# A change to a kernel

A Trainium2 kernel in Tile. Each change is traced through the code before it is run; then its result is given, and at the end why.

## The inputs

From the reference program:

~~~python
D_MODEL = 1024
BATCH = 1
SEQ = 512
DEPTH = 1
N_HEADS_A = 8
HEAD_DIM_A = 64
N_IDX_HEADS = 16
IDX_DIM = 64
TOPK_MAX = 256
N_HEADS_B = 8
QK_NOPE_DIM = 64
QK_ROPE_DIM = 32
V_DIM_B = 64
Q_LORA = 384
KV_LORA = 256
D_MIX = N_HEADS_A * HEAD_DIM_A + N_HEADS_B * V_DIM_B
D_FF = 2816
ROPE_THETA = 10000.0
EPS = 1e-6
Q_BLOCK = 128
PROJ_SIZES = (
    N_HEADS_A * HEAD_DIM_A,
    HEAD_DIM_A,
    HEAD_DIM_A,
    N_IDX_HEADS * IDX_DIM,
    IDX_DIM,
    N_IDX_HEADS,
    Q_LORA,
    KV_LORA,
    QK_ROPE_DIM,
)
D_PROJ = sum(PROJ_SIZES)
CTX_LEN = 256
GRID_W = 64
D_CONV = 1024
CONV_W = 3
N_Q_HEADS = 8
N_KV_HEADS = 2
HEAD_DIM = 128
GROUP = N_Q_HEADS // N_KV_HEADS
N_MOD = 9
Q_W = N_Q_HEADS * HEAD_DIM
KV_W = N_KV_HEADS * HEAD_DIM
PIECE_WIDTHS = (D_CONV, D_CONV, D_CONV, Q_W, KV_W, KV_W, 2 * D_MODEL)
D_IN = int(sum(PIECE_WIDTHS))
SPLITS = tuple(int(s) for s in np.cumsum(PIECE_WIDTHS)[:-1])
_drawn_inputs = setup_inputs
def setup_inputs(seed=0):
    out = dict(first_inputs(seed))
    for name, value in second_inputs(seed + 1).items():
        if name != "x":
            out[name + "_2"] = value
    return out
def setup_inputs(seed=0):
    import zlib
    import numpy as np
    out = dict(_drawn_inputs(seed))
    spreads = {}
    factors = {'g_q_lat': 5.279,
     'g_kv_lat': 3.717,
     'ctx_2': 8.0,
     'c_ctx_2': 3.475,
     'b_mod_2': 2.702,
     'norm1_g_2': 3.57,
     'norm3_g_2': 3.589,
     'q_norm_g_2': 8.0,
     'k_norm_g_2': 8.0}
    for name, (base, spread) in spreads.items():
        noise = np.random.default_rng([zlib.crc32(name.encode()), seed]).standard_normal(out[name].shape)
        drawn = base * np.exp(spread * noise) if base else spread * noise
        out[name] = __import__('jax').numpy.asarray(drawn.astype(out[name].dtype))
    for name, factor in factors.items():
        out[name] = (out[name] * factor).astype(out[name].dtype)
    return out
~~~

## The kernel

This version passes the check below. Parts that the changes do not touch are left out, as marked.

~~~python
import numpy as np
import concourse.bass as bass
import concourse.bacc as bacc
import concourse.tile as tile
from concourse import mybir
from concourse.bass_utils import run_bass_kernel_spmd
F32 = mybir.dt.float32
F32R = mybir.dt.float32r
AF = mybir.ActivationFunctionType
OP = mybir.AluOpType
AX = mybir.AxisListType
PS = bass.MemoryType.PSUM
D = 1024
S = 512
C = 256
KT = 8
FF = 22
EPS = 1e-6
NEG = -1e30
LOW = -3e38
GONE = -3.4e38
THETA = 10000.0
CH = 8
PARTS1 = [11, 11]
PARTS2 = [8, 7, 7]
VEC = {}
_n = 0
for _name, _w in (("g_ffn1", 8), ("g_mix", 8), ("g_ffn2", 8), ("g_final", 8), ("norm1", 8),
                  ("norm2", 8), ("norm3", 8), ("final", 8), ("b_mod", 72), ("conv0", 8),
                  ("conv1", 8), ("conv2", 8), ("q_lat", 3), ("kv_lat", 2), ("qA", 1), ("qB", 1),
                  ("kA", 1), ("kB", 1)):
    VEC[_name] = _n
    _n += _w
NVEC = _n
TABLES = ["ca", "sa", "ck", "sk", "cb", "sb", "cx", "sx"]
def tables():
    def ang(pos, dim_exp):
        inv = (THETA ** (-dim_exp)).astype(np.float32)
        return (pos.astype(np.float32)[None, :] * inv[:, None]).astype(np.float32)
    def cs(a):
        a = a.astype(np.float64)
        return np.cos(a).astype(np.float32), np.sin(a).astype(np.float32)
    pos = np.arange(S)
    a64 = ang(pos, np.arange(0, 64, 2) / 64.0)
    a32 = ang(pos, np.arange(0, 32, 2) / 32.0)
    inv = np.arange(32) / 32.0
    ax = np.concatenate([ang(pos // 64, inv), ang(pos % 64, inv)])
    k = np.concatenate([a64, a64, a32, np.zeros((48, S), np.float32)])
    out = []
    for a in (np.tile(a64, (4, 1)), k, np.tile(a32, (8, 1)), np.tile(ax, (2, 1))):
        out += list(cs(a))
    return np.ascontiguousarray(np.stack(out))
def blocks(w):
    k, f = w.shape
    return w.reshape(k // 128, 128, f // 128, 128).transpose(2, 0, 1, 3)
def pack(i):
    out = []
    n = [0]
    def add(b):
        b = b.reshape(-1, 128, 128)
        out.append(b)
        n[0] += len(b)
    def align(m):
        r = -n[0] % m
        if r:
            add(np.zeros((r, 128, 128), np.float32))
    def cols(w, idx):
        idx = np.asarray(idx)
        g = w[:, np.maximum(idx, 0)]
        if (idx < 0).any():
            g = np.where(idx >= 0, g, np.float32(0))
        return g
    def ffn(gate, up, down, parts, twice=False):
        g, u, d = blocks(gate), blocks(up), blocks(down)
        f0 = 0
        for n, p in enumerate(parts):
            f = f0
            if n == 0:
                for _ in range(2 if twice else 1):
                    add(np.stack([g[0], u[0], g[1], u[1]], 1))
                f = 2
            for f in range(f, f0 + p):
                add(g[f])
                add(u[f])
            for _ in range(2 if twice and n == len(parts) - 1 else 1):
                for m in range(KT):
                    add(d[m, f0:f0 + p])
            f0 += p
        align(CH)
    R = lambda a, m: list(range(a, a + m))
    ffn(i["w1_gate"][0], i["w1_up"][0], i["w1_down"][0], PARTS1)
    w = i["w_in"][0]
    qa, ka, va, qi, ki, wi, cq, ckv, kr = [int(v) for v in np.cumsum([0, 512, 64, 64, 1024, 64, 16, 384, 256])]
    for e in range(2):
        add(blocks(cols(w, R(ki + 32 * e, 32) + R(ka + 32 * e, 32) + R(kr + 16 * e, 16)
                        + ([-1] * 16 if e else R(wi, 16)) + R(va + 32 * e, 32))))
    def pairs(base, m):
        for p in range(m):
            for e in range(2):
                add(blocks(cols(w, sum([R(base + 64 * (4 * p + h) + 32 * e, 32) for h in range(4)], []))))
    pairs(qi, 4)
    add(blocks(w[:, cq:cq + 384]))
    add(blocks(w[:, ckv:ckv + 256]))
    wi_ = i["w_in"][0]
    def qaproj(p, e):
        add(blocks(cols(wi_, sum([R(qa + 64 * (4 * p + h) + 32 * e, 32) for h in range(4)], []))))
    qaproj(0, 0)
    w = i["w_uq"][0]
    for e in range(2):
        add(blocks(cols(w, sum([R(96 * h + 64 + 16 * e, 16) for h in range(8)], []))))
    qaproj(0, 1)
    wkv = i["w_ukv"][0]
    d = blocks(i["w_out"][0])
    def mla(p):
        add(blocks(cols(w, R(96 * 2 * p, 64) + R(96 * (2 * p + 1), 64))))
        add(blocks(cols(wkv, R(128 * 2 * p, 64) + R(128 * (2 * p + 1), 64))))
        if p % 2 == 0:
            align(2)
            add(blocks(cols(wkv, sum([R(128 * (2 * p + h) + 64, 64) for h in range(4)], []))).transpose(1, 0, 2, 3))
    def wout(h, m):
        add(d[m, 4 * h:4 * h + 4])
    for t in ORDER1:
        {"mla": mla, "wout": wout, "qa": qaproj}[t[1]](*t[2:])
    align(CH)
    ffn(i["w2_gate"][0], i["w2_up"][0], i["w2_down"][0], PARTS1)
    w = i["ffn1_w_in_2"][0]
    ffn(w[:, :2816], w[:, 2816:], i["ffn1_w_out_2"][0], PARTS2, True)
    w = i["w_in_2"][0]
    q0, k0, v0, g0 = 3072, 4096, 4352, 4608
    def half(base, e):
        return sum([R(base + 128 * h + 64 * a + 32 * e, 32) for h in range(2) for a in range(2)], [])
    for _ in range(2):
        for e in range(2):
            add(blocks(cols(w, half(k0, e))))
        add(blocks(w[:, v0:v0 + 256]).transpose(1, 0, 2, 3))
    wb = blocks(w)
    for what, m, e in ORDER2:
        if what == "conv":
            add(wb[(8, 16, 0)[e] + m])
        else:
            add(blocks(cols(w, half(q0 + 256 * m, e))))
    bc, ba = blocks(i["w_branch_conv_2"][0]), blocks(i["w_branch_attn_2"][0])
    gt = g0 // 128
    for m in range(KT):
        add(wb[gt + m])
        add(bc[m])
        add(wb[gt + 8 + m])
        add(ba[m])
    add(blocks(i["w_out_2"][0]))
    w = i["ffn2_w_in_2"][0]
    ffn(w[:, :2816], w[:, 2816:], i["ffn2_w_out_2"][0], PARTS1)
    align(CH)
    a = np.concatenate(out)
    return np.ascontiguousarray(a.reshape(-1, CH, 128, 128).transpose(0, 2, 1, 3)).reshape(-1, 128, CH * 128)
ORDER1 = [(-1, "mla", 0), (-1, "qa", 1, 0), (-1, "qa", 1, 1), (0, "mla", 1), (1, "mla", 2), (2, "mla", 3)]
ORDER1 += [(10 + _m, "wout", 1, _m) for _m in range(8)] + [(99, "wout", 0, _m) for _m in range(8)]
ORDER2 = [("q", _p, _e) for _p in range(4) for _e in range(2)] + [("conv", _m, _e) for _m in range(8) for _e in range(3)]
def host(i):
    f = lambda a: np.asarray(a)
    i = {k: f(v) for k, v in i.items()}
    col = lambda a: a.reshape(-1, 128).T
    vec = np.zeros((128, NVEC), np.float32)
    def put(name, a):
        a = np.asarray(a)
        vec[:, VEC[name]:VEC[name] + a.shape[1]] = a
    for name, key in (("g_ffn1", "g_ffn1"), ("g_mix", "g_mix"), ("g_ffn2", "g_ffn2"), ("norm1", "norm1_g_2"),
                      ("norm2", "norm2_g_2"), ("norm3", "norm3_g_2"), ("b_mod", "b_mod_2"),
                      ("q_lat", "g_q_lat"), ("kv_lat", "g_kv_lat")):
        put(name, col(i[key][0]))
    put("g_final", col(i["g_final"]))
    put("final", col(i["final_g_2"]))
    for j in range(3):
        put(f"conv{j}", col(i["conv_w_2"][0, j]))
    for n in "qk":
        g = i[f"{n}_norm_g_2"][0].reshape(2, 2, 32)
        for e, c in ((0, "A"), (1, "B")):
            put(n + c, np.tile(g[:, e].reshape(64), 2)[:, None])
    return {
        "xT": np.ascontiguousarray(i["x"][0].T).reshape(KT, 128, S),
        "ctxT": np.ascontiguousarray(i["ctx_2"][0].T.reshape(4, 2, 128, C).transpose(0, 2, 1, 3)).reshape(4, 128, 2 * C),
        "W": pack(i),
        "wmod": np.ascontiguousarray(i["w_mod_2"][0].T.reshape(72, 128, 2, 512).transpose(0, 2, 1, 3)),
        "cc": np.ascontiguousarray(np.broadcast_to(
            np.stack([i["c_2"][0], i["c_ctx_2"]]).reshape(2, 2, 1, 512), (2, 2, 128, 512))),
        "vec": vec,
        "tab": tables(),
    }
def build(nc, tc, a, o, stop=None):
    from contextlib import ExitStack
    with ExitStack() as es:
        pool = lambda name, bufs, **kw: es.enter_context(tc.tile_pool(name=name, bufs=bufs, **kw))
        P = dict(c=pool("consts", 1), sm=pool("small", 6), w=pool("weights", 3), a=pool("attn", 24),
                 s=pool("slots", 58), p=pool("psum", 8, space=PS),
                 d=pool("dram", 8, space=bass.MemoryType.DRAM))
        with tc.manual_schedule(engines={mybir.EngineType.PE, mybir.EngineType.SP}):
            body(nc, tc, a, o, P, stop)
def body(nc, tc, a, o, P, stop):
    V, A, G, T, Y = nc.vector, nc.scalar, nc.gpsimd, nc.tensor, nc.sync
    cp = P["c"]
    def f32(t):
        return t.bitcast(F32)
    def slot(name, dt=F32):
        return P["s"].tile([128, 512], dt, name=name, tag="s")
    def aslot(name, dt=F32):
        return P["a"].tile([128, 512], dt, name=name, tag="a")
    def psum(name):
        return P["p"].tile([128, 512], F32, name=name, tag="p")
    def small(name, w=1):
        return P["sm"].tile([128, w], F32, name=name)
    st = {"n": 0, "lo": V}
    nch = a["W"].shape[0]
    def dma(dst, src):
        Y.dma_start(dst, src)
    raw, conv_ = {}, {}
    def parts(c):
        n = 2 if c == 0 else 1
        return [slice(i * CH * 128 // n, (i + 1) * CH * 128 // n) for i in range(n)]
    def wload(c):
        if c < nch:
            raw[c] = P["w"].tile([128, CH * 128], F32, name="wraw")
            for r in parts(c):
                dma(raw[c][:, r], a["W"][c][:, r])
    def wsplit(c):
        if c < nch:
            w = raw.pop(c)
            hi = P["w"].tile([128, CH * 128], F32R, name="whi")
            lo = P["w"].tile([128, CH * 128], F32R, name="wlo")
            for r in parts(c):
                A.activation(hi[:, r], w[:, r], AF.Copy)
                st["lo"].tensor_tensor(lo[:, r], w[:, r], f32(hi[:, r]), op=OP.subtract)
            conv_[c] = hi, lo
    def take(n):
        got = []
        for _ in range(n):
            b = st["n"]
            st["n"] += 1
            if b % CH == 0:
                c = b // CH
                conv_.pop(c - 1, None)
                wload(c + 3)
                for i in {0: (0, 1), 1: (2, 3)}.get(c, (c + 2,)):
                    wsplit(i)
            j = b % CH
            got.append(tuple(t[:, 128 * j:128 * j + 128] for t in conv_[b // CH]))
        return got
    def take_wide(n):
        b = st["n"]
        assert b % n == 0 and CH % n == 0
        take(n)
        j = b % CH
        return tuple(t[:, 128 * j:128 * (j + n)] for t in conv_[b // CH])
    def align(n):
        st["n"] += -st["n"] % n
    def mm1(p, w, act, first, last):
        (wh, wl), (h, l) = w, act
        T.matmul(p, wh, h, start=first, stop=False)
        T.matmul(p, wh, l, start=False, stop=False)
        T.matmul(p, wl, h, start=False, stop=last)
    def mm(p, ws, acts):
        n = len(acts)
        for k in range(n):
            mm1(p, ws[k], acts[k], k == 0, k == n - 1)
    def split(src, alloc=slot, lo=None, n=512, name="sp"):
        h = alloc(name + "h", F32R)
        l = alloc(name + "l", F32R)
        A.activation(h[:, :n], src, AF.Copy)
        (lo or V).tensor_tensor(l[:, :n], src, f32(h[:, :n]), op=OP.subtract)
        return h, l
    vec = cp.tile([128, NVEC], F32, name="vec")
    vc = lambda name, k=0: vec[:, VEC[name] + k:VEC[name] + k + 1]
    vcs = lambda name, w=8: vec[:, VEC[name]:VEC[name] + w]
    ones = cp.tile([128, 1], F32, name="ones")
    V.memset(ones, 1.0)
    A.activation(cp.tile([128, 1], F32, name="silu_table"), ones, AF.Silu)
    x = [slot("x")]
    dma(x[0], a["xT"][0])
    dma(vec, a["vec"])
    wload(0)
    def x_load(k):
        if k < KT:
            x.append(slot("x"))
            dma(x[k], a["xT"][k])
    x_load(1)
    wload(1)
    ident = cp.tile([128, 128], F32, name="ident")
    V.memset(ident, 1.0)
    G.affine_select(out=ident, in_=ident, pattern=[[1, 128]], compare_op=OP.is_equal, fill=0.0, base=0,
                    channel_multiplier=-1)
    identr = cp.tile([128, 128], F32R, name="identr")
    V.tensor_copy(identr, ident)
    half2 = cp.tile([128, 2], F32, name="half2")
    V.memset(half2, 0.0)
    for e in range(2):
        V.memset(half2[64 * e:64 * e + 64, e:e + 1], 1.0)
    mhalf = cp.tile([128, 8], F32, name="mhalf")
    G.memset(mhalf, -0.5)
    cmf = cp.tile([128, 128], F32, name="cmf")
    G.memset(cmf, 0.0)
    G.affine_select(out=cmf, in_=cmf, pattern=[[-1, 128]], compare_op=OP.is_ge, fill=NEG, base=0,
                    channel_multiplier=1)
    cmask = cp.tile([128, 128], F32R, name="cmask")
    V.tensor_copy(cmask, cmf)
    def colsum(sq, n, rhs=None):
        rhs = ones if rhs is None else rhs
        w = rhs.shape[-1]
        p = psum("ss")
        for j in range(n // 128):
            T.matmul(p[:, w * j:w * j + w], sq[:, 128 * j:128 * j + 128], rhs, start=True, stop=True)
        return p[:, :w * n // 128]
    def rstd(src, inv, post=None, base=None):
        w = src.shape[-1]
        v = small("var", 8)[:, :w]
        if base is None:
            V.tensor_scalar(v, src, inv, EPS, op0=OP.mult, op1=OP.add)
        else:
            V.scalar_tensor_tensor(v, src, inv, base, op0=OP.mult, op1=OP.add)
        y = small("rstd", 8)[:, :w]
        G.tensor_tensor(y, v, mhalf[:, :w], op=OP.pow)
        if post is not None:
            V.tensor_scalar(y, y, post, None, op0=OP.mult)
        return y
    def bcast(y, n, per=1, name="rb", alloc=slot, first=None):
        p = psum("bc")
        if per > 1:
            w = y.shape[-1]
            wide = alloc("wide")
            V.tensor_copy(wide[:, :n].rearrange("p (c d) -> p c d", c=w), y.unsqueeze(2).to_broadcast([128, w, n // w]))
        for j in range(n // 128):
            l = wide[:, 128 * j:128 * j + 128] if per > 1 else y[:, j:j + 1].to_broadcast([128, 128])
            T.matmul(p[:, 128 * j:128 * j + 128], l, ident, start=True, stop=True)
        if first is not None:
            V.tensor_tensor(first, first, p[:, :n], op=OP.mult)
        rb = alloc(name)
        A.activation(rb[:, :n], p[:, :n], AF.Copy)
        return rb
    pending, fresh = [], []
    def tick():
        for g in list(pending):
            if next(g, "end") == "end":
                pending.remove(g)
        pending.extend(fresh)
        fresh.clear()
    def later(g):
        next(g)
        fresh.append(g)
    def drain(until=lambda: not pending and not fresh):
        while not until():
            tick()
    class Squares:
        def __init__(self):
            self.acc = None
        def add(self, t, scale=None, eng=None, last=False):
            s = slot("sq")[:, :t.shape[-1]]
            if scale is None:
                A.activation(s, t, AF.Square)
            else:
                A.activation(s, t, AF.Square, scale=scale)
            if last:
                self.last = s
            elif self.acc is None:
                self.acc = s
            else:
                (eng or G).tensor_tensor(self.acc, self.acc, s, op=OP.add)
        def early(self, inv=1.0, eps=0.0):
            self.base = small("base", 4)
            V.tensor_scalar(self.base, colsum(self.acc, 512), inv, eps, op0=OP.mult, op1=OP.add)
    def gsplit1(t, gain):
        h = slot("xh", F32R)
        l = slot("xl", F32R)
        A.activation(h, t, AF.Identity, scale=gain)
        V.scalar_tensor_tensor(l, t, gain, f32(h), op0=OP.mult, op1=OP.subtract)
        return h, l
    def silu_mul(pg, pu, rb, n=512):
        s = slot("silu")[:, :n]
        if rb is not None:
            g = slot("gate")[:, :n]
            V.tensor_tensor(g, pg, rb, op=OP.mult)
            A.activation(s, g, AF.Silu)
            V.tensor_tensor(g, pu, rb, op=OP.mult)
            G.tensor_tensor(s, s, g, op=OP.mult)
        else:
            A.activation(s, pg, AF.Silu)
            V.tensor_tensor(s, pu, s, op=OP.mult)
        return s
    wm = {"n": 0}
    macc = {e: cp.tile([128, 2, w], F32, name=f"macc{e}") for e, w in ((0, 72), (1, 40))}
    def mod_side(n):
        cc = {}
        def f():
# ... lines 390 to 395 left out
            for _ in range(n):
# ... lines 397 to 401 left out
                dma(t, a["wmod"][c, h])
                for e in range(2 if c < 40 else 1):
                    j = slot("junk")
                    V.scalar_tensor_tensor(j, t, 1.0, cc[e, h], op0=OP.mult, op1=OP.mult,
                                           accum_out=macc[e][:, h, c:c + 1])
        return f
    def mod_end():
        out = []
        for e, w in ((0, 72), (1, 40)):
            m = cp.tile([128, w], F32, name=f"mod{e}")
            V.tensor_tensor(m, macc[e][:, 0, :], macc[e][:, 1, :], op=OP.add)
            V.tensor_tensor(m, m, vcs("b_mod", w), op=OP.add)
            out.append(m)
        return out
    def ffn(acts, rb, parts, down, side=None, post=None):
        for n, p in enumerate(parts):
            hs = []
            def emit(pg, pu):
                hs.append(split(silu_mul(pg, pu, rb), alloc=aslot if len(hs) < 11 else slot, lo=G, name="ff"))
                if side:
                    side()
            f0 = 0
            if n == 0:
                ps = [psum("pk") for _ in range(4)]
                for k in range(KT):
                    act = acts(k) if callable(acts) else acts[k]
                    ws = take(4)
                    for q in range(4):
# ... lines 430 to 437 left out
            for f in range(f0, p):
                pg, pu = psum("pg"), psum("pu")
                mm(pg, take(8), acts)
                if n == 0 and f == f0:
                    if rb is not None:
                        rb = rb.bc()
                    emit(*ps[:2])
                mm(pu, take(8), acts)
                if n == 0 and f == f0:
                    emit(*ps[2:])
                emit(pg, pu)
            for m in range(KT):
                pd = psum("pd")
                mm(pd, take(p), hs)
                down(m, pd)
                if post and n == len(parts) - 1:
                    post(m)
                if side:
# ... lines 456 to 458 left out
        def __init__(self, f):
            self.f, self.got = f, []
        def __call__(self, k):
            return self.f(k)
    class Rms:
        def __init__(self, sq, n=512, inv=1.0 / D, post=None, alloc=slot):
            self.sq, self.n, self.inv, self.post, self.alloc = sq, n, inv, post, alloc
        def ss(self):
            self.y = rstd(colsum(self.sq.acc, self.n), self.inv, self.post)
        def bc(self):
            return bcast(self.y, self.n, alloc=self.alloc)[:, :self.n]
    def finish(ts):
        for k in range(KT):
            dma(o[k], ts[k])
    def down_half(m, pd):
        V.scalar_tensor_tensor(x[m], pd, 0.5, x[m], op0=OP.mult, op1=OP.add)
    class Next:
        def __init__(self, gain, keep=None):
            self.gain, self.acts, self.sq, self.keep = gain, [], Squares(), keep
        def __call__(self, m):
            self.acts.append(gsplit1(x[m], vc(self.gain, m)))
            self.sq.add(x[m], eng=V if m == KT - 1 else G)
            self.rms = Rms(self.sq)
            if self.keep is not None:
                dma(self.keep[m], x[m])
    def start_k(k):
        r = gsplit1(x[k], vc("g_ffn1", k))
        x_load(k + 2)
        if k == 0:
            wload(2)
        sq0.add(x[k])
        return r
    sq0 = Squares()
    dx1 = P["d"].tile([KT, 128, 512], F32, name="dx1", tag="dx")
# ... lines 493 to 499 left out
    def table(name):
        if name not in tab:
            t = slot("t" + name)
            dma(t, a["tab"][TABLES.index(name)])
            tab[name] = t
        return tab[name]
    def project(tiles, acts, name="pj"):
        tick()
        p = psum(name)
        mm(p, take(tiles), acts)
        return p
    def rope(pA, pB, c, s, eng=None):
        eng = eng or G
        t = [aslot("rp") for _ in range(4)]
        V.tensor_tensor(t[0], pA, c, op=OP.mult)
        V.tensor_tensor(t[1], pB, s, op=OP.mult)
        eng.tensor_tensor(t[0], t[0], t[1], op=OP.subtract)
        V.tensor_tensor(t[2], pA, s, op=OP.mult)
        V.tensor_tensor(t[3], pB, c, op=OP.mult)
        eng.tensor_tensor(t[2], t[2], t[3], op=OP.add)
        return t[0], t[2]
    def rsplit(ab, n=512, lo=G):
        return [split(t, alloc=aslot, n=n, lo=lo, name="rs") for t in ab]
    def spill(ab, n=512):
        d = P["d"].tile([4, 128, n], F32, name="spill", tag=f"d{n}")
        for r in range(2):
            for e in range(2):
                dma(d[2 * e + r], f32(ab[r][e][:, :n]))
        return d
# ... lines 529 to 537 left out
    def kstack(r0):
        h = slot("ksh", F32R)
        l = slot("ksl", F32R)
        for r in range(2):
            dma(f32(h[64 * r:64 * r + 64]), dk[0][0:2, r0:r0 + 32, :])
        dma(f32(l[:64]), dk[0][2:4, r0:r0 + 32, :])
        return h, l
    ki, ka = [], []
    krs = slot("krs", F32R)
    def k_side():
        r = rsplit(rope(*pk, ckr, skr, V), lo=V)
        yield
        dk.append(spill(r))
        yield
        ki.extend(kstack(0))
        ka.extend(kstack(32))
        for r, c in enumerate((0, 2, 0)):
            dma(f32(krs[32 * r:32 * r + 32]), dk[0][c:c + 2, 64:80, :])
    vah = slot("vah", F32R).rearrange("p (j e d) -> p j e d", j=4, e=2)
    val = slot("val", F32R).rearrange("p (j e d) -> p j e d", j=4, e=2)
    wi = cp.tile([128, 4, 16], F32, name="wi")
# ... lines 559 to 575 left out
    def stacks(d, hs):
        out = []
        for h in hs:
            t = slot("qs", F32R)
            dma(f32(t), d[:, 32 * h:32 * h + 32, :])
            out.append(t)
        return out
    def stack_logits(p, q, k, j, last=True):
        n = 128 * (j + 1)
        T.matmul(p[:, :n], q[:, 128 * j:128 * j + 128], k[0][:, :n], start=True, stop=False)
        T.matmul(p[:, :n], q[:64, 128 * j:128 * j + 128], k[1][:64, :n], start=False, stop=last)
# ... lines 587 to 595 left out
    def index(pr, hs):
        drain(lambda: pr in qst)
        for h in hs:
            for j in range(1, 4):
                n = 128 * (j + 1)
                p = psum("pi")
                stack_logits(p, qst[pr][h], ki, j)
                r = aslot("relu")
                A.activation(r[:, :n], p[:, :n], AF.Relu)
                V.scalar_tensor_tensor(score[j][:, :n], r[:, :n], wi[:, j, 4 * pr + h:4 * pr + h + 1],
                                       score[j][:, :n], op0=OP.mult, op1=OP.add)
    def q_side(key, ab, store=qst, wait=1):
        r = rsplit(ab, lo=V)
        yield
        d = spill(r)
        for _ in range(wait):
            yield
        store[key] = stacks(d, range(4))
# ... lines 614 to 618 left out
    for pr in range(1, 4):
        p = [project(8, acts)]
        if pr > 2:
            index(*heads.pop(0))
        p.append(project(8, acts))
        later(q_side(pr, rope(*p, car, sar, V)))
        if pr > 1:
            index(*heads.pop(0))
    def latent_raw(n, idx):
        raw, sq = [], Squares()
        for i in range(n):
            p = project(8, acts)
            t = slot("lat")
            V.tensor_tensor(t, p, rb, op=OP.mult)
            sq.add(t)
            raw.append(t)
            for _ in range(idx.pop(0) if idx else 0):
                index(*heads.pop(0))
        return raw, sq
    class Latent:
        def __init__(self, raw, sq, gain, inv, post=None):
            self.raw, self.gain = raw, gain
            self.rms = Rms(sq, 512, inv, post)
        def acts(self):
            r = self.rms.bc()
            out = []
            for m, t in enumerate(self.raw):
                V.scalar_tensor_tensor(t, t, vc(self.gain, m), r, op0=OP.mult, op1=OP.mult)
                out.append(split(t, lo=G, name="lt"))
            return out
    def topk():
        for r in range(16):
            for j in range(1, 4):
                n = 128 * (j + 1)
                m8 = P["sm"].tile([128, 8], F32, name="m8")
                V.max(m8, score[j][:, :n])
                V.match_replace(out=score[j][:, :n], in_to_replace=m8, in_values=score[j][:, :n],
                                imm_value=GONE)
                yield
    lq = Latent(*latent_raw(3, [1, 2, 2]), "q_lat", 1.0 / 384, 96.0 ** -0.5)
    raw0, sq0 = latent_raw(1, [])
    lq.rms.ss()
    lkv = project(8, acts)
    raw0.append(slot("lat"))
    V.tensor_tensor(raw0[1], lkv, rb, op=OP.mult)
    sq0.add(raw0[1])
    lkv = Latent(raw0, sq0, "kv_lat", 1.0 / 256)
    for t in (car, sar):
        V.tensor_scalar(t, t, 0.125, None, op0=OP.mult)
    qas, qap = {}, []
    def qa_proj(pr, e):
        qap.append(project(8, acts))
        if e:
            later(q_side(pr, rope(*qap, car, sar), qas, 5))
            qap.clear()
    qn = lq.acts()
    tcb, tsb = table("cb"), table("sb")
    qa_proj(0, 0)
    lkv.rms.ss()
    p = project(3, qn), project(3, qn)
    dpe = []
    def pe_side():
        r = rsplit(rope(*p, tcb, tsb, V), lo=V)
        yield
        dpe.append(spill(r))
        yield
    later(pe_side())
    kvn = lkv.acts()
    qa_proj(0, 1)
    PC = (slice(0, 128), slice(0, 256), slice(128, 512), slice(0, 512))
    PT = (0, 1, 0, 2)
    def soft(qk, mask):
        pt = [psum("pS") for _ in range(3)]
        Pt = [aslot("P") for _ in range(3)]
        ps = [pt[PT[j]][:, PC[j]] for j in range(4)]
        Ps = [Pt[PT[j]][:, PC[j]] for j in range(4)]
        ssum = small("ssum", 4)
        nm = small("nm", 4)
        for js in ((0, 2), (1,), (3,)):
            for j in js:
                qk(ps[j], j)
                mask(ps[j], j)
            for j in js:
                V.tensor_reduce(nm[:, j:j + 1], ps[j], axis=AX.X, op=OP.max, negate=True)
                A.activation(Ps[j], ps[j], AF.Exp, bias=nm[:, j:j + 1], accum_out=ssum[:, j:j + 1])
        def norm():
            ri = small("ri", 4)
            V.reciprocal(ri, ssum)
            for j in range(4):
                G.tensor_scalar(Ps[j], Ps[j], ri[:, j:j + 1], 1.0, op0=OP.mult, op1=OP.mult)
        return Ps, norm
    def trans(Ps):
        out = {}
        for kbs in ((0,), (1, 3), (2,)):
            pt = psum("pT")
            w = 0
            where = {}
            for kb in kbs:
                where[kb] = slice(w, w + 512 - 128 * kb)
                for j in range(kb, 4):
                    T.transpose(pt[:, w:w + 128], Ps[j][:, 128 * kb:128 * kb + 128], ident)
                    w += 128
            th = aslot("Th", F32R)
            tl = aslot("Tl", F32R)
            A.activation(th[:, :w], pt[:, :w], AF.Copy)
            V.tensor_tensor(tl[:, :w], pt[:, :w], f32(th[:, :w]), op=OP.subtract)
            for kb in kbs:
                out[kb] = th[:, where[kb]], tl[:, where[kb]]
        return out
    def pv(tr, vpad):
        po = psum("pO")
        for kb in (0, 1, 3, 2):
            vh, vl = vpad(kb)
            q0 = 128 * kb
            h, l = tr[kb]
            T.matmul(po[:, q0:], vh, h, start=kb == 0, stop=False, skip_group_check=True)
            T.matmul(po[:, q0:], vl, h, start=False, stop=False, skip_group_check=True)
            T.matmul(po[:, q0:], vh, l, start=False, stop=kb == 2, skip_group_check=True)
        return po
    def dmask(p, j):
        T.matmul(p, identr, masks[j][:, :128 * (j + 1)] if j else cmask, start=False, stop=True)
    def mmask(p, j):
        T.matmul(p[:, 128 * j:128 * j + 128], identr, cmask, start=False, stop=True)
    outs, mouts = [], []
    def out_half(lst, e, po):
        if e == 0:
            lst.append((slot("oh", F32R), slot("ol", F32R)))
        h, l = lst[-1]
        r = slice(64 * e, 64 * e + 64)
        A.activation(h[r], po[r], AF.Copy)
        V.tensor_tensor(l[r], po[r], f32(h[r]), op=OP.subtract)
    def dsa(h):
        drain(lambda: h // 4 in qas)
        q = qas[h // 4][h % 4]
        Ps, norm = soft(lambda p, j: stack_logits(p, q, ka, j, last=False), dmask)
        def rest(tr):
            out_half(outs, h % 2, pv(tr, lambda kb: tuple(t[:, kb].rearrange("p e d -> p (e d)")
                                                          for t in (vah, val))))
        return norm, lambda: trans(Ps), rest
    mp = {}
    def mla_proj(pr):
        pq = project(3, qn)
        pk = project(2, kvn)
        qnope = split(pq, name="qn")
        knope = split(pk, name="kn")
        if pr % 2 == 0:
            align(2)
            ws = [take_wide(2), take_wide(2)]
            vs = []
            for b in range(2):
                pw = psum("pv")
                for i in range(2):
                    t0, c = 256 * b + 128 * i, slice(256 * i, 256 * i + 256)
                    for k in range(2):
                        h, l = (t[:, t0:t0 + 128] for t in kvn[k])
                        wh, wl = ws[k]
                        T.matmul(pw[:, c], h, wh, start=k == 0, stop=False)
                        T.matmul(pw[:, c], l, wh, start=False, stop=False)
                        T.matmul(pw[:, c], h, wl, start=False, stop=k == 1)
                vs.append(split(pw, name="v"))
            mp["v"] = vs
        v = [[t[:, 256 * (kb % 2) + 128 * (pr % 2):256 * (kb % 2) + 128 * (pr % 2) + 128]
              for t in mp["v"][kb // 2]] for kb in range(4)]
        mp[pr] = qnope, knope, v
        if dpe:
            qpe_load(pr)
    qpes = {}
    def qpe_load(pr):
        if pr in qpes:
            return
        qpes[pr] = []
        for e in range(2):
            t = slot("qpe", F32R)
            hh = 16 * (2 * pr + e)
            for r, c in enumerate((0, 0, 2)):
                dma(f32(t[32 * r:32 * r + 32]), dpe[0][c:c + 2, hh:hh + 16, :])
            qpes[pr].append(t)
    def mla(hd):
        (qh, ql), (kh, kl), v = mp[hd // 2]
        drain(lambda: dpe)
        qpe_load(hd // 2)
        qpe = qpes[hd // 2]
        e = hd % 2
        r = slice(64 * e, 64 * e + 64)
        def qk(p, j):
            n = 128 * (j + 1)
            c = slice(128 * j, 128 * j + 128)
            T.matmul(p, qh[r, c], kh[r, :n], start=True, stop=False)
            T.matmul(p, ql[r, c], kh[r, :n], start=False, stop=False)
            T.matmul(p, qh[r, c], kl[r, :n], start=False, stop=False)
            T.matmul(p, qpe[e][:96, c], krs[:96, :n], start=False, stop=False)
        Ps, norm = soft(qk, mmask)
        def rest(tr):
            out_half(mouts, e, pv(tr, lambda kb: v[kb]))
        return norm, lambda: trans(Ps), rest
    nx = Next("g_ffn2")
    def wout(h, m):
        if h == 1:
            x[m] = slot("x")
            dma(x[m], dx1[m])
        pd = psum("pd")
        mm(pd, take(4), (outs, mouts)[h])
        V.tensor_tensor(x[m], pd, x[m], op=OP.add)
        if h == 0:
            nx(m)
    order = list(ORDER1)
    def fill(i):
        while order and order[0][0] <= i:
            t = order.pop(0)
            {"mla": mla_proj, "wout": wout, "qa": qa_proj}[t[1]](*t[2:])
    fill(-1)
    trs, rests, prev = {}, {}, None
    for i in range(18):
        if i == 8:
            for _ in topk():
                pass
            masks = {}
            for j in range(1, 4):
                n = 128 * (j + 1)
                masks[j] = slot("mask", F32R)
                V.tensor_scalar(masks[j][:, :n], score[j][:, :n], -3.3e38, NEG, op0=OP.is_gt, op1=OP.mult)
        if i < 16:
            norm, tf, rests[i] = mla(i) if i < 8 else dsa(i - 8)
            norm()
        fill(i)
        if i > 0 and prev:
            trs[i - 1] = prev()
        prev = tf if i < 16 else None
        if i > 1:
            rests.pop(i - 2)(trs.pop(i - 2))
        if i == 5:
            st["lo"] = V
    fill(99)
    align(CH)
    if stop == 2:
        return finish(x)
    st["lo"] = V
    md = {}
    def derive():
        ml, mc = mod_end()
        def gain(name, m, i, nm, base=None):
            t = cp.tile([128, 8], F32, name=nm)
            V.scalar_tensor_tensor(t, m[:, 8 * i:8 * i + 8], 1.0, vcs(name), op0=OP.add, op1=OP.mult)
            if base:
                V.tensor_tensor(t, t, vcs(base), op=OP.mult)
            return t
        def halved(m, i, nm):
            t = cp.tile([128, 8], F32, name=nm)
            V.tensor_scalar(t, m[:, 8 * i:8 * i + 8], 0.5, None, op0=OP.mult)
            return t
        md.update(ml=ml, mc=mc, g1c=gain("norm1", mc, 1, "g1c"), g1x=gain("norm1", ml, 1, "g1x", "g_final"),
                  g2c=gain("norm2", mc, 4, "g2c"), g2x=gain("norm2", ml, 4, "g2x"),
                  g3x=gain("norm3", ml, 7, "g3x"), h2x=halved(ml, 2, "h2x"), h2c=halved(mc, 2, "h2c"),
                  h8x=halved(ml, 8, "h8x"))
    col = lambda name, k: md[name][:, k:k + 1]
    mls = lambda i: (lambda k: md["ml"][:, 8 * i + k:8 * i + k + 1])
    mcs = lambda i: (lambda k: md["mc"][:, 8 * i + k:8 * i + k + 1])
    cx = []
    cxt = lambda k: cx[k // 2][:, 256 * (k % 2):256 * (k % 2) + 256]
    def shifted(t, shift, h, l):
        A.activation(h, t, AF.Identity, bias=shift)
        V.scalar_tensor_tensor(l, t, shift, f32(h), op0=OP.add, op1=OP.subtract)
    class Ctx:
        def __init__(self, gain, shift):
            self.gain, self.shift, self.sq = gain, shift, None
        def square(self, t):
            if self.sq is None:
                self.sq = Squares()
            self.sq.add(t, eng=V)
        def squares(self):
            sq = self.sq
            s = slot("sq")[:, :256]
            V.tensor_tensor(s, sq.acc[:, :256], sq.acc[:, 256:], op=OP.add)
            sq.acc = s
            self.rms = Rms(sq, 256)
        def acts(self):
            r = self.rms.bc()
            out = []
            for k in range(KT):
                if k % 2 == 0:
                    H, L, t = slot("ch", F32R), slot("cl", F32R), slot("ct")
                c = slice(256 * (k % 2), 256 * (k % 2) + 256)
                V.scalar_tensor_tensor(t[:, c], cxt(k), col(self.gain, k), r, op0=OP.mult, op1=OP.mult)
                shifted(t[:, c], self.shift(k), H[:, c], L[:, c])
                out.append((H[:, c], L[:, c]))
            return out
    class Mod:
        def __init__(self, gain, shift, final=False):
            self.gain, self.shift, self.final = gain, shift, final
            self.xg, self.sq, self.sq1 = [], Squares(), Squares()
        def __call__(self, m):
            e = V if m > KT - 3 else G
            self.sq.add(x[m], eng=e, last=m == KT - 1)
            if self.final:
                self.sq1.add(x[m], scale=vc("g_final", m), eng=e, last=m == KT - 1)
            t = slot("xg")
            A.activation(t, x[m], AF.Identity, scale=col(self.gain, m))
            self.xg.append(t)
        def ss(self):
            self.sq.early(1.0 / D, EPS)
            if self.final:
                self.sq1.early()
            y = rstd(colsum(self.sq.last, 512), 1.0 / D, base=self.sq.base)
            if self.final:
                self.y0 = y
                t = small("t4", 4)
                s1 = small("s1", 4)
                V.tensor_tensor(s1, colsum(self.sq1.last, 512), self.sq1.base, op=OP.add)
                V.tensor_tensor(t, y, y, op=OP.mult)
                V.tensor_tensor(t, t, s1, op=OP.mult)
                y1 = rstd(t, 1.0 / D)
                y = small("y01", 4)
                V.tensor_tensor(y, self.y0, y1, op=OP.mult)
            self.y = y
        def bc(self):
            self.r = bcast(self.y, 512, first=self.xg[0])
        def act(self, k, even=()):
            t = self.xg[k]
            if k:
                (V if k in even else G).tensor_tensor(t, t, self.r, op=OP.mult)
            h, l = slot("xh", F32R), slot("xl", F32R)
            shifted(t, self.shift(k), h, l)
            return h, l
    nm = Mod("g1x", mls(0), final=True)
    def post(m):
        if m == 0:
            mod_side(200)()
            derive()
            for k in range(4):
                t = slot("cx")
                dma(t, a["ctxT"][k])
                cx.append(t)
            c1 = md["c1"] = Ctx("g1c", mcs(0))
        nm(m)
        c1 = md["c1"]
        if m == 2:
            for t in cx:
                c1.square(t)
            c1.squares()
        if m == 4:
            c1.rms.ss()
        if m == 5:
            md["ca"] = c1.acts()
    ffn(nx.acts, nx.rms, PARTS1, down_half, mod_side(3), post)
    if stop == 3:
        return finish(x)
    ca = md["ca"]
    nm2 = Mod("g2x", mls(3))
    for n, p in enumerate(PARTS2):
        hs, hc = [], []
        def emit_c(pg, pu):
            sc = silu_mul(pg, pu, None, 256)
            f = len(hc)
            if f % 2 == 0:
                emit_c.t = slot("fch", F32R), slot("fcl", F32R)
            H, L = (t[:, 256 * (f % 2):256 * (f % 2) + 256] for t in emit_c.t)
            A.activation(H, sc, AF.Copy)
            G.tensor_tensor(L, sc, f32(H), op=OP.subtract)
            hc.append((H, L))
        def emit_x(pg, pu):
            hs.append(split(silu_mul(pg, pu, None), alloc=aslot, lo=G, name="ff"))
        f0 = 0
        if n == 0:
            ps = [psum("pc")[:, :256] for _ in range(4)]
            for k in range(KT):
                ws = take(4)
                for q in range(4):
                    mm1(ps[q], ws[q], ca[k], k == 0, k == KT - 1)
                if k == 2:
                    nm.ss()
                if k == 5:
                    nm.bc()
                    xa = [nm.act(0)]
            pcs = ps
            ps = [psum("pk") for _ in range(4)]
            for k in range(KT):
                if k:
                    xa.append(nm.act(k))
                ws = take(4)
                for q in range(4):
                    mm1(ps[q], ws[q], xa[k], k == 0, k == KT - 1)
                if k in (1, 3):
                    emit_c(*pcs[k - 1:k + 1])
            emit_x(*ps[:2])
            emit_x(*ps[2:])
            rb0 = bcast(nm.y0, 512)
            for k in range(KT):
                V.scalar_tensor_tensor(x[k], x[k], vc("g_final", k), rb0, op0=OP.mult, op1=OP.mult)
            f0 = 2
        for f in range(f0, p):
            ws = take(16)
            pc = psum("pc")
            mm(pc[:, :256], ws[:8], ca)
            mm(pc[:, 256:], ws[8:], ca)
            emit_c(pc[:, :256], pc[:, 256:])
            pg, pu = psum("pg"), psum("pu")
            mm(pg, ws[:8], xa)
            mm(pu, ws[8:], xa)
            emit_x(pg, pu)
        last = n == len(PARTS2) - 1
        def down_c(m, ws):
            pc = psum("pc")
            mm(pc[:, :256], ws, hc)
            V.scalar_tensor_tensor(cxt(m), pc[:, :256], col("h2c", m), cxt(m), op0=OP.mult, op1=OP.add)
        if last:
            c2 = Ctx("g2c", mcs(3))
            for m in range(KT):
                down_c(m, take(p))
                if m % 2:
                    c2.square(cx[m // 2])
            c2.squares()
        for m in range(KT):
            ws = take(p)
            pd = psum("pd")
            mm(pd, ws, hs)
            V.scalar_tensor_tensor(x[m], pd, col("h2x", m), x[m], op0=OP.mult, op1=OP.add)
            if last:
# ... lines 1036 to 1038 left out
                if m == 3:
                    ca = c2.acts()
            else:
                down_c(m, ws)
    align(CH)
# ... lines 1044 to 1047 left out
    def assemble(ab, e, dst, n, c0=0):
        for i in range(2):
            for r in range(2):
                dma(f32(dst[i][64 * r:64 * r + 64, c0:c0 + n]), f32(ab[r][i][64 * e:64 * e + 64, :n]))
# ... lines 1052 to 1075 left out
    def heads_out(name, lst):
        def done(ab):
            for e in range(2):
                t = slot(name + "h", F32R), slot(name + "l", F32R)
                assemble(ab, e, t, 512)
                lst.append(t)
        return done
    kc = slot("kch", F32R), slot("kcl", F32R)
    def kc_out(ab):
        for e in range(2):
            assemble(ab, e, kc, 256, 256 * e)
    vt = {}
    def values(b, src, ws):
        p = psum("pv")
        for i in range(2):
            c = slice(256 * i, 256 * i + 256)
            j = i if b == 0 else 2 * (b - 1) + i
            for k in range(KT):
                h, l = (t[:, 128 * j:128 * j + 128] for t in src[k])
                wh, wl = ws[k]
                T.matmul(p[:, c], h, wh, start=k == 0, stop=False)
                T.matmul(p[:, c], l, wh, start=False, stop=False)
                T.matmul(p[:, c], h, wl, start=False, stop=k == KT - 1)
        vt[b] = split(p, name="vt")
# ... lines 1100 to 1106 left out
    dx = P["d"].tile([KT, 128, 512], F32, name="dx2", tag="dx")
# ... lines 1108 to 1118 left out
    def vblk(kb, kv):
        c = slice(256 * (kb % 2) + 128 * kv, 256 * (kb % 2) + 128 * kv + 128)
        return tuple(t[:, c] for t in vt[kb // 2])
    oh = []
    class Head:
        def __init__(self, q, kv):
            self.q, self.kv = q, kv
            self.P0, self.P1 = [], []
            self.sums = small("sums", 8)
        def logits(self, j2):
# ... lines 1129 to 1144 left out
            for e in range(2):
# ... lines 1146 to 1151 left out
                self.P1.append(P1t[:, cb])
        def norm(self, j2):
            c = slice(2 * j2, 2 * j2 + 2)
            ri = small("ri2", 2)
            V.tensor_tensor(ri, self.sums[:, c], self.sums[:, 4 + 2 * j2:6 + 2 * j2], op=OP.add)
            V.reciprocal(ri, ri)
            for e in range(2):
                for t in (self.P1[2 * j2 + e], self.P0[2 * j2 + e]):
                    G.tensor_scalar(t, t, ri[:, e:e + 1], 1.0, op0=OP.mult, op1=OP.mult)
        def trans(self, kb):
            pt = psum("pT")
            for j in range(4):
                src = self.P1[j][:, 128 * kb:128 * kb + 128] if kb < 2 else self.P0[j][:, 128 * (kb - 2):128 * (kb - 1)]
                T.transpose(pt[:, 128 * j:128 * j + 128], src, ident)
            return split(pt, alloc=aslot, name="T")
        def pv(self, po, tr, kb):
            vh, vl = vblk(kb, self.kv)
            th, tl = tr
            T.matmul(po, vh, th, start=kb == 0, stop=False)
            T.matmul(po, vl, th, start=False, stop=False)
            T.matmul(po, vh, tl, start=False, stop=kb == 5)
    qt, qp = [], []
    def qproj(m, e):
        qp.append(project(8, xa))
        if e:
            later(headnorm(*qp, vc("qA"), vc("qB"), 512, 128.0 ** -0.5, (cX, sX), heads_out("q", qt)))
            qp.clear()
    yc, cvp = [], []
    def conv(m, part):
# ... lines 1181 to 1191 left out
        if part == 2:
            y = cvp[0]
            V.tensor_tensor(y, cvp[2], y, op=OP.mult)
            yc.append(split(y, alloc=slot if m < 6 else aslot, lo=G, name="yc"))
            cvp.clear()
    order = list(ORDER2)
    def nxt():
        if order:
            t = order.pop(0)
            (conv if t[0] == "conv" else qproj)(*t[1:])
    for _ in range(11):
        nxt()
    prev = None
    for h in range(9):
        drain(lambda: len(qt) > min(h, 7))
        cur = Head(qt[h], h // 4) if h < 8 else None
        tr = {}
        if prev:
            po = psum("pO")
            tr[0], tr[1] = prev.trans(0), prev.trans(1)
        if cur:
            cur.logits(0)
        nxt()
        if prev:
            prev.pv(po, tr[0], 0)
            prev.pv(po, tr[1], 1)
            tr[2], tr[3] = prev.trans(2), prev.trans(3)
        if cur:
            cur.norm(0)
            cur.logits(1)
        else:
            nxt()
        if prev:
            prev.pv(po, tr[2], 2)
            prev.pv(po, tr[3], 3)
            tr[4], tr[5] = prev.trans(4), prev.trans(5)
        if cur:
            cur.norm(1)
        nxt()
        if prev:
            prev.pv(po, tr[4], 4)
            prev.pv(po, tr[5], 5)
            oh.append(split(po, name="o"))
        prev = cur
    while order:
        nxt()
# ... lines 1238 to 1259 left out
    def down8(m, pd):
        V.scalar_tensor_tensor(x[m], pd, col("h8x", m), x[m], op0=OP.mult, op1=OP.add)
    fin = {}
    def post8(m):
        if not fin:
            fin["sq"], fin["x"] = Squares(), []
        fin["sq"].add(x[m], eng=V if m > KT - 3 else G, last=m == KT - 1)
        t = slot("xf")
        A.activation(t, x[m], AF.Identity, scale=vc("final", m))
        fin["x"].append(t)
# ... lines 1270 to 1274 left out
    for k in range(KT):
        t = fin["x"][k]
        (G if k % 3 == 2 else V).tensor_tensor(t, t, r, op=OP.mult)
        dma(o[k], t)
    assert st["n"] == a["W"].shape[0] * CH, (st["n"], a["W"].shape)
def kernel(**inputs):
    nc = bacc.Bacc("TRN2", target_bir_lowering=False, num_devices=1)
    arrays = {"in_" + k: v for k, v in host(inputs).items()}
    a = {k[3:]: nc.dram_tensor(k, v.shape, mybir.dt.from_np(v.dtype), kind="ExternalInput").ap()
         for k, v in arrays.items()}
    o = nc.dram_tensor("out", (KT, 128, S), F32, kind="ExternalOutput").ap()
    with tile.TileContext(nc, schedule_with_timeline_sim=True) as tc:
        build(nc, tc, a, o)
    r = run_bass_kernel_spmd(nc, [arrays], core_ids=[0])
    y = np.asarray(r.results[0]["out"]).reshape(D, S)
    return np.ascontiguousarray(y.T)[None]
~~~

## The check

Each version is built for the chip and then run in the instruction-level simulator with its race detector on. The run must end, and the outputs must be finite and agree with the reference within bounds. A version can fail by a data race, a semaphore race, a deadlock, NaN or inf, wrong values, a read of memory that it has not written, or a refusal by the build. The simulator fills memory that was never written with NaN and refuses most reads of bytes that still belong to an earlier tile. Tile gives a tile its slot at its first write; tiles of one tag take their slots in the order in which the code first writes them, while other ready work may be reordered; a deadlock over slots is found when the kernel is built.

## Change 1, to the kernel above

~~~diff
--- before.py
+++ after.py
@@ -153,7 +153,7 @@
     a = np.concatenate(out)
     return np.ascontiguousarray(a.reshape(-1, CH, 128, 128).transpose(0, 2, 1, 3)).reshape(-1, 128, CH * 128)
 ORDER1 = [(-1, "mla", 0), (-1, "qa", 1, 0), (-1, "qa", 1, 1), (0, "mla", 1), (1, "mla", 2), (2, "mla", 3)]
-ORDER1 += [(10 + _m, "wout", 1, _m) for _m in range(8)] + [(99, "wout", 0, _m) for _m in range(8)]
+ORDER1 += [(11 + _m, "wout", 1, _m) for _m in range(8)] + [(99, "wout", 0, _m) for _m in range(8)]
 ORDER2 = [("q", _p, _e) for _p in range(4) for _e in range(2)] + [("conv", _m, _e) for _m in range(8) for _e in range(3)]
 def host(i):
     f = lambda a: np.asarray(a)
@@ -827,7 +827,7 @@
             t = order.pop(0)
             {"mla": mla_proj, "wout": wout, "qa": qa_proj}[t[1]](*t[2:])
     fill(-1)
-    trs, rests, prev = {}, {}, None
+    tfs, trs, rests = {}, {}, {}
     for i in range(18):
         if i == 8:
             for _ in topk():
@@ -838,14 +838,14 @@
                 masks[j] = slot("mask", F32R)
                 V.tensor_scalar(masks[j][:, :n], score[j][:, :n], -3.3e38, NEG, op0=OP.is_gt, op1=OP.mult)
         if i < 16:
-            norm, tf, rests[i] = mla(i) if i < 8 else dsa(i - 8)
+            norm, tfs[i], rests[i] = mla(i) if i < 8 else dsa(i - 8)
             norm()
         fill(i)
-        if i > 0 and prev:
-            trs[i - 1] = prev()
-        prev = tf if i < 16 else None
-        if i > 1:
-            rests.pop(i - 2)(trs.pop(i - 2))
+        for q in (i - 2,) if i < 6 else (i - 2, i - 1) if i == 6 else (i - 1,):
+            if q in tfs:
+                trs[q] = tfs.pop(q)()
+            if q - 1 in trs:
+                rests.pop(q - 1)(trs.pop(q - 1))
         if i == 5:
             st["lo"] = V
     fill(99)
~~~

### Trace

1. The diff, hunk by hunk.
 - `ORDER1`: the `("wout", 1, m)` keys move from 10..17 to 11..18. The list order and the tuples' other fields stay. It touches weight chunks, `mouts`, `x[m]` (tag "s") and psum `pd`.
 - `trs, rests, prev` becomes `tfs, trs, rests`, three dicts.
 - The softmax call now stores `tfs[i]`. The transposes and P·V run from a loop over `q`: lag 2 for i < 6, heads 4 and 5 at i = 6, lag 1 afterwards. It touches tag "a" (24 slots: `P`, `Th`, `Tl`), tag "p" (8 banks), and the time for which `v` tiles of tag "s" stay live.

2. Is the packed weight order still the order of `take`? `pack` walks `for t in ORDER1` and ignores `t[0]`; `fill` pops from the front of the same list. Keys are -1, -1, -1, 0, 1, 2, 11..18, 99, still ascending, so nothing is blocked by an earlier larger key. fill(11) to fill(17) emit m = 0..6. m = 7 has key 18 and is emitted by `fill(99)`, ahead of the eight `wout(0, m)`. The sequence is identical, so every block reaches its own matmul.

3. Does every head get exactly one transpose and one P·V? By hand:
 - i = 0: q = -2, nothing. i = 1: q = -1, nothing.
 - i = 2: q = 0: trans 0; -1 is not in `trs`.
 - i = 3: trans 1, rest 0. i = 4: trans 2, rest 1. i = 5: trans 3, rest 2.
 - i = 6: q = 4: trans 4, rest 3; q = 5: trans 5, rest 4.
 - i = 7: trans 6, rest 5. i = 8: trans 7, rest 6. i = 9: trans 8, rest 7.
 - i = 16: trans 15, rest 14. i = 17: 16 is not in `tfs`, but 15 is in `trs`: rest 15.
 All sixteen occur once and in ascending order. `out_half` appends at e == 0 and uses `lst[-1]` at e == 1, so the ascending order keeps the pairs right.

4. Is `mouts` complete before `wout(1, 0)`? It reads all four pairs. rest 7 is emitted at i = 9, and the first `wout(1, ...)` at fill(11). `wout(0, ...)` needs `outs`, complete at i = 17 with rest 15, and comes in `fill(99)`. For m = 7, `wout(1, 7)` writes `x[7]` before `wout(0, 7)` reads it. The producers come first.

5. Do the deferred closures capture something that changes? `lambda: trans(Ps)` and `rest` hold locals of their own call of `mla` or `dsa`: `Ps`, `e`, `v`. `dsa`'s `q` is its own local, so the new loop variable `q` at body level does not replace it. `v` for pair 0 is the list of views made at `mla_proj(0)`; `mp["v"]` is rebound at `mla_proj(2)`, but the views stay with the old tiles. `prev` is set to None again before the later head loop reads it, and `tf` has no reader left. No name is stale.

6. Can tag "a" run out while heads are held back? Each head has 3 `P` tiles and 6 `Th`/`Tl` tiles. At i = 3: P1, P2, P3 are 9, and T0 is 6, giving 15. Trans 1 then adds 6, naively 21.
 Exact release order: each `Th` is written after the transposes of its group. Group (0,) brings 9 + 6 + 2 = 17. Group (1, 3) comes after the last read of the tile with j = 1 and of the one with j = 3, since kb = 2 reads j = 2 and 3: tile 1 only is free, 8 + 6 + 4 = 18. Group (2,) is written after all of P1 has been read: 6 + 6 + 6 = 18. So the peak is 18, against 15 at lag 1.

7. What else of tag "a" is live then? `q_side(1, ...)` starts at `qa_proj(1, 1)` in fill(-1); its `rsplit` makes 4 `rs` tiles before the first yield. The generator moves only on `tick`, called by `project` and `drain`. `mla_proj` uses neither. `drain(lambda: dpe)` stops at once: `pe_side` was queued before `qa_proj(0, 1)`, moved to pending there, and appended at `qa_proj(1, 0)`. So the `spill` that last reads those 4 is traced only in the drain of `dsa(0)`, i = 8.
 Then 18 + 4 = 22 of 24, even if those four last that long. Naive whole-head counting gives 25, but the transposes' order in step 6 corrects it.

8. Could a further unseen resident tip that over? The allocation of `score` is left out, so its tag cannot be told. If it were three "a" tiles, 25 would be reached only while the `rs` tiles stay live. The spill is on SP, whose stream is manual and in code order. After fill(2) the printed loop emits no SP work until the drain at i = 8: `qpe_load` ran in `mla_proj`, and no `take` occurs before fill(11). So the spill can issue once the DMAs up to fill(2) are done, which do not need i = 3's slots. By then the count with `score` is 21. At i = 2 only 9 + 6 + 4 + 3 = 22 is the upper bound. No cycle appears on the printed lines.

9. At i = 6, two transposes occur: P4, P5, P6 = 9 and T3 = 6, with trans 4 peaking at 18 again. rest 3 then ends T3, and trans 5 starts from P5, P6, T4 = 12, peaking at 15. From i = 7 the lag is one head.

10. PSUM: `soft` takes three banks, read by Exp in the same call; `trans` takes three, evacuated in the same call, and `pv` one, evacuated by `out_half` in the same `rest`. No bank's use is carried between trips, so 8 suffice. Within `pv` the kb = 0 matmul has start=True over all 512 columns and the rest accumulate in the same bank; this group is uninterrupted in its bank, as the Trainium skill's PSUM page requires for `first_mm`.

11. Tag "s": pair 0's four `v` tiles live until rest 3, now at i = 6 rather than 5, beside the four of `mla_proj(2)`. Meanwhile `mouts` starts one trip later and `x[m]` loads come one trip later. Near the end, `mouts` (8) stay until `wout(1, 7)`, before `nx` allocates anything for `wout(0, 0)`. Some residents are left out, so a full sum cannot be formed; the growth is small.

12. Do the small tiles survive the delay? `norm()` is still called right after `soft`, so `ssum`, `nm` and `ri` are finished before the next head. `trans` reads only `Ps`, after G's normalisation; Tile tracks that dependency and adds the semaphore.

13. Forecast. Indices, weights and values are preserved. The riskiest point is the third head of `P` tiles in tag "a" at i = 3, beside four lingering `rs` tiles; the release of `P` during `trans` and the SP spill being free to issue after fill(2) close it. Left-out residents keep a small chance of a slot deadlock. A pass is expected.

Verdict before the run: it passes the check (chance of passing: 84 in 100).

### Result

The version passed the check.

## Why change 1 passed

A near version read memory that it had not written, or went out of bounds:

~~~text
RuntimeError: Attempt to read data for sbuf tensor oh_5398 (id: 1051) accessed memory that's potentially conflicting with
  - sq_3682 (line 203, 
~~~

From that version to this one:

~~~diff
--- before.py
+++ after.py
@@ -154,5 +154,5 @@
     return np.ascontiguousarray(a.reshape(-1, CH, 128, 128).transpose(0, 2, 1, 3)).reshape(-1, 128, CH * 128)
 ORDER1 = [(-1, "mla", 0), (-1, "qa", 1, 0), (-1, "qa", 1, 1), (0, "mla", 1), (1, "mla", 2), (2, "mla", 3)]
-ORDER1 += [(10 + _m, "wout", 1, _m) for _m in range(8)] + [(99, "wout", 0, _m) for _m in range(8)]
+ORDER1 += [(11 + _m, "wout", 1, _m) for _m in range(8)] + [(99, "wout", 0, _m) for _m in range(8)]
 ORDER2 = [("q", _p, _e) for _p in range(4) for _e in range(2)] + [("conv", _m, _e) for _m in range(8) for _e in range(3)]
 def host(i):
@@ -842,5 +842,5 @@
             norm()
         fill(i)
-        for q in (i - 2,) if i < 16 else (i - 2, i - 1) if i == 16 else (i - 1,):
+        for q in (i - 2,) if i < 6 else (i - 2, i - 1) if i == 6 else (i - 1,):
             if q in tfs:
                 trs[q] = tfs.pop(q)()
~~~

The place most easily broken is `wout(1, m)`, whose `mm(pd, take(4), (outs, mouts)[h])` reads all four `mouts` pairs. The second half of pair 3, rows 64 to 127, is written only by `out_half` in `rest` of head 7. Inside a trip `fill(i)` stands before the loop over `q`.

Here q = i - 1 from i = 7, so head 7 is transposed at i = 8 and its `rest` runs at i = 9. The first `wout(1, 0)` has key 11 and is emitted at i = 11.

In the near version the lag stayed 2 up to i = 15, so `rest` of head 7 came at i = 10, after `fill(10)` had already emitted `wout(1, 0)` with key 10. By then head 6, at i = 9, had appended the pair and written rows 0 to 63. The matmul read the full tile, whose other half still belonged to an earlier `sq` tile. The message names `oh` and `sq`; `slot("oh", F32R)` in `out_half` is the likely reader's tile, since `split(po, name="o")` writes all rows.

By hand either differing hunk alone puts the write first (not run). The rule is in the code: program order fixes which writes a read can depend on. The message shows the checker refusing a read of another tile's bytes.

On a chip. No chip run of this version is shown, and a pass in the simulator leaves that open.

The trace in hindsight. The forecast was right. Step 4 decided it: `rest` of head 7 at i = 9, first `wout(1, ...)` at i = 11. The last step ranked tag "a" as riskiest instead.

Step 6, "the last read of the tile with j = 1 and of the one with j = 3": j = 3 is read again for kb = 2; only tile 1 is free, and 18 stands. Step 7, "`mla_proj` uses neither": it calls `project` twice, and each call ticks. So `pe_side` appends to `dpe` in `mla_proj(0)`, not at `qa_proj(1, 0)`, and the spill of `q_side(1, ...)` is traced in fill(0), not in the drain of `dsa(0)`; that drain stops at once, since `qas[0]` is stored in fill(1). Step 8 repeats the late spill and the drain at i = 8; the bound of 22 in step 7 still holds, because the `rs` tiles go earlier. Step 12, "are finished before the next head": they are only emitted before it.

Step 8 guessed about `score`, and step 11 rested on left-out residents. The pass settles that tags "a" and "s" build without a slot deadlock.

To carry over. When a software-pipelined loop changes its lag, find the trip in which the last producer of each shared list runs and compare it with the trip, and the place within it, of the first consumer queued by a fixed key. For a read of the full tile, a tile written in two halves by two heads counts as written only after the second.
